# A change to a kernel

A Trainium2 kernel in raw Bass. Each change is traced through the code before it is run; then its result is given, and at the end why.

## The inputs

From the reference program:

~~~python
D_MODEL = 1024
BATCH = 1
SEQ = 512
DEPTH = 2
GRID_W = 64
CTX_LEN = 256
HEAD_DIM = 64
N_Q_HEADS = 8
N_KV_HEADS = 2
GQA_GROUP = N_Q_HEADS // N_KV_HEADS
ATTN_WIDTH = N_Q_HEADS * HEAD_DIM
KV_WIDTH = N_KV_HEADS * HEAD_DIM
CONV_GROUPS = 4
CONV_WIDTH = CONV_GROUPS * 64
CONV_K = 3
FOURIER_GROUPS = 4
FOURIER_GROUP_DIM = 64
FOURIER_WIDTH = FOURIER_GROUPS * FOURIER_GROUP_DIM
N_BRANCHES = 3
D_FF = 4 * D_MODEL
Q_BLOCK = 128
ROPE_THETA = 10000.0
ROPE_HALF = HEAD_DIM // 2
EPS = 1e-6
N_MOD = 6
OFF_B = 0
OFF_C = OFF_B + CONV_WIDTH
OFF_X = OFF_C + CONV_WIDTH
OFF_F = OFF_X + CONV_WIDTH
OFF_Q = OFF_F + FOURIER_WIDTH
OFF_K = OFF_Q + ATTN_WIDTH
OFF_V = OFF_K + KV_WIDTH
OFF_G = OFF_V + KV_WIDTH
IN_WIDTH = OFF_G + N_BRANCHES * D_MODEL
N_EVEN = (DEPTH + 1) // 2
N_ODD = DEPTH // 2
CONF_WIDTH = D_MODEL // 2
CONF_KERNEL = 31
LRU_WIDTH = D_MODEL // 2
LRU_HEADS = 8
LRU_HEAD_DIM = LRU_WIDTH // LRU_HEADS
LRU_CONV = 4
LRU_C = 8.0
AB_OUT = CONF_WIDTH + LRU_WIDTH
def setup_inputs(seed=0):
    out = dict(first_inputs(seed))
    for name, value in second_inputs(seed + 1).items():
        if name != "x":
            out[name + "_2"] = value
    return out
def setup_inputs(seed=0):
    import zlib
    import numpy as np
    out = dict(_drawn_inputs(seed))
    spreads = {}
    factors = {'ctx': 2.874,
     'g_q': 8.0,
     'g_k': 8.0,
     'conf_ln_b_2': 3.896,
     'lru_b_a_2': 22.341,
     'lru_b_x_2': 8.0}
    for name, (base, spread) in spreads.items():
        noise = np.random.default_rng([zlib.crc32(name.encode()), seed]).standard_normal(out[name].shape)
        drawn = base * np.exp(spread * noise) if base else spread * noise
        out[name] = __import__('jax').numpy.asarray(drawn.astype(out[name].dtype))
    for name, factor in factors.items():
        out[name] = (out[name] * factor).astype(out[name].dtype)
    return out
~~~

## The kernel

This version passes the check below. Parts that the changes do not touch are left out, as marked.

~~~python
from contextlib import ExitStack
import numpy as np
import concourse.bass as bass
from concourse import mybir
F32 = mybir.dt.float32
F32R = mybir.dt.float32r
ALU = mybir.AluOpType
ACT = mybir.ActivationFunctionType
AX_X = mybir.AxisListType.X
P = 128
D = 1024
KB = D // P
SEQ = 512
CTX = 256
DEPTH = 2
HEAD = 64
N_HEADS = 8
N_MOD = 6
# ... lines 19 to 21 left out
R = 4
TILE = KB * P
LEAD = 3
# ... lines 25 to 27 left out
Z_B, Z_C, Z_X, Z_F, Z_Q, Z_K = 0, 2, 4, 6, 8, 12
# ... lines 29 to 31 left out
MOD_AT = tuple(u for u in range(60) for _ in range(2 if u % 16 == 4 else 1))
MOD_BUFFERS = 3
assert len(MOD_STEPS) == len(MOD_AT)
def mod_last(i, k):
    return max(n for n, (a, b, _) in enumerate(MOD_STEPS) if (a, b) == (i, k))
# ... lines 37 to 39 left out
HEAD_BLOCKS = (Z_K, Z_Q, Z_Q + 1, Z_Q + 2, Z_Q + 3)
# ... lines 41 to 75 left out
def plan():
    steps, at = [], 0
    def add(kind, n, layer=0, stream="main"):
        nonlocal at
# ... lines 80 to 101 stand in the diff
    add("mix_out", 8, 0)
    add("post_mix", 0, 0)
    add("pre_ffn", 0, 0)
    add("ffn", FFN_TILES, 0)
# ... lines 106 to 116 left out
def stream_tiles(w):
# ... lines 118 to 140 left out
        for kind, i in fill_tiles(layer, stream):
# ... lines 142 to 158 left out
        for first, n in FFN_GROUPS:
# ... lines 160 to 167 left out
    for kind, layer, stream, at in plan()[0]:
        assert at == len(out), (kind, at, len(out))
        if (kind, layer, stream) in MOD_GROUPS:
# ... lines 171 to 175 left out
        if kind == "front":
            for block in FRONT:
                if block == "dft":
                    dft()
                elif block == "mix":
# ... lines 181 to 187 stand in the diff
        elif kind == "merge":
            cols(w["w_in"][layer], 14 * P + 2 * D, 8)
            for m in range(0, KB, 2):
                both = [w["w_attn_out"][layer][:, n * P:(n + 1) * P] for n in (m, m + 1)]
# ... lines 192 to 286 left out
class Counts:
    def __init__(self):
        self.n, self.i, self.per, self.at = {}, None, {}, {}
    def now(self, sem, more=0):
        n = self.n.get(id(sem), 0) + more
        if self.i is not None and id(sem) in self.per:
            return self.i * self.per[id(sem)] + n
        assert self.i is None or n - more == self.at.get(id(sem), 0), "a count that changes in a loop"
        return n
    def next(self, sem, n=1):
        self.n[id(sem)] = self.n.get(id(sem), 0) + n
        return self.now(sem)
# ... lines 299 to 307 left out
def build(nc, ws, vecs, mats, ropes, x_in, ctx_in, bv_in, out, upto=None):
# ... lines 309 to 312 left out
    with ExitStack() as stack:
        def sb(name, shape, dt=F32):
            return stack.enter_context(nc.sbuf_tensor(name, shape, dt))
        def sem(name):
            return stack.enter_context(nc.semaphore(name))
# ... lines 318 to 321 left out
        xc = sb("xc", [P, KB, CTX])
        h_hi = sb("h_hi", [P, KB, SEQ], F32R)
        h_lo = sb("h_lo", [P, KB, SEQ], F32R)
        y_hi = sb("y_hi", [P, KB, SEQ], F32R)
        y_lo = sb("y_lo", [P, KB, SEQ], F32R)
# ... lines 327 to 331 left out
        mod = sb("mod", [P, DEPTH, N_MOD * KB, 2])
        gain = sb("gain", [P, DEPTH, 2, 2, KB])
# ... lines 334 to 348 left out
        bank = [stack.enter_context(nc.psum_tensor(f"bank{i}", [P, SEQ], F32)) for i in range(4, 8)]
        ring = stack.enter_context(nc.psum_tensor("ring", [P, R, SEQ], F32))
        ones, ident, head_ones, rot = (mat[:, i * P:(i + 1) * P] for i in range(4))
# ... lines 352 to 369 left out
        def v(name, i=0):
            return vec[:, VCOL[name][0] + i:VCOL[name][0] + i + 1]
# ... lines 372 to 381 left out
        evac = sem("evac")
        sq_ready = sem("sq_ready")
        ss_ready = sem("ss_ready")
        root_ready = sem("root_ready")
        t_ready = sem("t_ready")
        hi_ready = sem("hi_ready")
        lo_ready = sem("lo_ready")
# ... lines 389 to 406 left out
        s_qn = sem("q_normed")
        s_rot = sem("rotated")
        s_rot_read = sem("rotated_read")
# ... lines 410 to 414 left out
        s_turned = sem("v_turned")
# ... lines 416 to 467 left out
        s_rstd = sem("rstd_ready")
        s_rspread = sem("rstd_spread")
# ... lines 470 to 477 left out
        block = stack.enter_context(nc.Block())
        def length(stream):
            return SEQ if stream == "main" else CTX
        def x_of(stream):
            return x if stream == "main" else xc
        class ModGroups:
            def __init__(self, kind, layer, stream, first):
                self.layer, self.g0, self.n = MOD_GROUPS.get((kind, layer, stream), (0, 0, 0))
# ... lines 486 to 490 left out
            def bank(self, g):
                return ring[:, self.free[g % len(self.free)], :]
            def rows(self, g):
                return z[0:4, Z_X + g % 2, :]
        def summed(kind, layer, stream):
# ... lines 496 to 501 stand in the diff
        def gate_out(i):
            m, branch = M_ORDER[i // 2], i % 2
            return scr[:, m % 2, :] if branch else z[:, m, :]
# ... lines 505 to 556 left out
            t = fl.tiles.index(("mod", 2 * half))
# ... lines 558 to 573 left out
        def square_at(k, first, last=None):
# ... lines 575 to 587 left out
        def grouped(eng, n, first, body, C, per=None, size=R):
# ... lines 589 to 609 left out
        def _(sp):
# ... lines 611 to 635 left out
            for t in range(mid, end):
                load(t, ws[t], t - R + 1)
                for tile in range(N_MOD * KB):
                    before = MOD_AT[mod_last(*divmod(tile - MOD_BUFFERS, KB))] if tile >= MOD_BUFFERS else -LEAD - R
# ... lines 640 to 649 left out
        def _(act):
            C = Counts()
            def split(c, off=0):
                t = c + LEAD
                if isinstance(off, int) and t >= n_tiles:
                    return
                act.wait_ge(loaded[t % R], off * (16 // R) + 16 * (t // R + 1))
                act.wait_ge(tile_done, off + (t + 1))
                nc.scalar.activation(w_hi[:, t % R, :], raw[:, t % R, :], ACT.Copy).then_inc(w_hi_ready, 1)
            def done(c, off=0):
                act.wait_ge(tile_done, off + (c + 1 + R))
# ... lines 661 to 673 left out
            def upper(n, src, dst, bias=None):
                for k in range(n):
                    act.wait_ge(t_ready, C.next(t_ready))
                    if bias is None:
                        nc.scalar.activation(dst(k), src(k), ACT.Copy).then_inc(hi_ready, 1)
                    else:
                        nc.scalar.activation(dst(k), src(k), ACT.Identity, bias=bias(k)).then_inc(hi_ready, 1)
            def column_roots(T, cols=root_cols):
                for tt in range(T // P):
                    nc.scalar.activation(cols[:, tt:tt + 1], bank[tt][:, 0:1], ACT.Sqrt, bias=eps[:, 0:1],
                                         scale=1.0 / D).then_inc(root_ready, 1)
            def root_table():
                nc.scalar.activation(unused_root[:, :], eps[:, 0:1], ACT.Sqrt)
# ... lines 687 to 703 left out
            def ab(first):
# ... lines 705 to 719 left out
                def lru_gates(c):
                    split(c)
                    for b in range(4):
# ... lines 723 to 727 left out
                        nc.scalar.activation(z[:, 8 + b, :], bank[i][:, :], ACT.Tanh, bias=half_ba[:, b:b + 1],
                                             scale=0.5).then_inc(s_gread, 1)
                        nc.scalar.activation(scr[:, b, :], bank[i + 1][:, :], ACT.Tanh, bias=half_bx[:, b:b + 1],
                                             scale=0.5).then_inc(s_gread, 1)
# ... lines 732 to 863 left out
            def step(ins):
                ins.then_inc(act_own, 1)
                act.wait_ge(act_own, C.next(act_own))
# ... lines 867 to 877 left out
            def mlstm(first):
# ... lines 879 to 909 left out
                def v_upper(h):
                    act.wait_ge(s_turned, C.next(s_turned))
                    nc.scalar.activation(v_parts(y_hi, h), turned_bank(h).rearrange("p (t d) -> p t d", d=P), ACT.Copy)\
                        .then_inc(hi_ready, 1)
                def fill(h, n):
# ... lines 915 to 922 left out
                    if t % 2 or h == 7:
                        nc.scalar.activation(z[:, 8 + h, :], fill_bank(h, 1), ACT.Tanh, bias=o_bias[:, h:h + 1],
                                             scale=0.5).then_inc(s_gate_read, 1)
# ... lines 926 to 957 left out
                nc.scalar.activation(small[:, 32:64], bank[1][:, 0:32], ACT.Sqrt, scale=4.0 / P)\
                    .then_inc(root_ready, 1)
                upper(N_HEADS, head_out, lambda k: h_hi[:, k, :])
            def norm(layer, stream, first, part):
# ... lines 962 to 967 left out
                if part:
                    act.wait_ge(ss_ready, C.next(ss_ready))
# ... lines 970 to 979 left out
            def mod_rows(mg, g):
                done(mg.first + 4 * g + 3)
                if g >= 2:
                    act.wait_ge(s_mod_cols, C.now(s_mod_rows) - 1)
                nc.scalar.activation(mg.rows(g), mg.bank(g)[0:4, :], ACT.Copy).then_inc(s_mod_rows, 1)
                C.next(s_mod_rows)
            def v_tile(stream, c):
                T = length(stream)
                split(c)
                done(c)
                nc.scalar.activation(z[:, 13, :T], bank[2][:, :T], ACT.Copy).then_inc(evac, 1)
            def v_upper(stream):
                T = length(stream)
                act.wait_ge(s_turned, C.next(s_turned))
                kt = 0 if stream == "main" else SEQ // P
                nc.scalar.activation(v_hi[:, kt:kt + T // P, :, 0:HEAD].rearrange("p k g d -> p (k g) d"),
                                     bank[3][:, :T].rearrange("p (k d) -> p k d", d=HEAD),
                                     ACT.Copy).then_inc(hi_ready, 1)
            def head_tile(layer, stream, c, n, ss0):
                T, b = length(stream), HEAD_BLOCKS[n]
                split(c)
                done(c)
                g = v(f"gq{layer}" if n else f"gk{layer}")
                if n >= 3:
                    act.wait_ge(ss_ready, ss0 + n - 2)
                nc.scalar.activation(scr[:, (2, 3, 1, 2, 3)[n], :T], ring[:, c % R, :T], ACT.Square).then_inc(sq_ready, 1)
                nc.scalar.activation(z[:, b, :T], ring[:, c % R, :T], ACT.Copy, scale=g).then_inc(evac, 1)
            def head_roots(n, T, ss0):
                act.wait_ge(ss_ready, ss0 + n + 1)
                w = 2 * (T // P)
                nc.scalar.activation(head_root(n, w), bank[0][:, 8 * n:8 * n + w], ACT.Sqrt, bias=eps[:, 0:1],
                                     scale=1.0 / HEAD).then_inc(root_ready, 1)
                act.wait_ge(s_head_rstd, C.next(s_head_rstd))
# ... lines 1013 to 1035 stand in the diff
                done(first + 4)
                for tt in range(T // P):
                    nc.scalar.activation(y_hi[:, 4 + tt, :], bank[tt][:, :], ACT.Copy).then_inc(hi_ready, 1)
                head_tile(layer, stream, first + 5, 2, ss0)
                for c in range(first + 6, first + 6 + nf):
                    split(c)
                done(first + 5 + nf)
                for fb in range(2):
                    nc.scalar.activation(y_hi[:, 2 + fb, :T], bank[fb][:, :T], ACT.Copy).then_inc(hi_ready, 1)
# ... lines 1045 to 1060 left out
            def attention(layer, stream, first):
# ... lines 1062 to 1065 left out
                def fill(i):
                    for t, k in fl.share(i):
# ... lines 1068 to 1072 left out
                        if kind == "gate":
# ... lines 1074 to 1078 left out
                            nc.scalar.activation(gate_out(n)[:, :T], fl.bank(fl.job[t])[:, :], ACT.Tanh,
                                                 scale=0.5)\
                                .then_inc(s_gate_read, 1)
                        elif kind == "mod" and n % 2:
                            done(c)
                            nc.scalar.activation(fl.rows(n // 2), fl.bank(fl.job[t])[0:4, 0:256],
                                                 ACT.Copy).then_inc(s_gate_read, 1)
                def unnormed(h):
# ... lines 1087 to 1089 left out
                    nc.scalar.activation(z[s, Z_Q + b, :T], ps[0:HEAD, :T], ACT.Copy).then_inc(s_on, 1)
                    nc.scalar.activation(scr[r:r + 1, 2 + h // 4, :T], ps[HEAD:HEAD + 1, :T], ACT.Copy)\
                        .then_inc(s_on, 1)
                def shift(h):
                    act.wait_ge(s_mrow, C.next(s_mrow))
                    act.wait_ge(s_q, C.next(s_q, 2))
                    nc.scalar.activation(y_lo[SHIFT:SHIFT + 1, 6 + h % 2, :T], bank[2 + h % 2][0:1, :T], ACT.Copy,
                                         scale=-1.0).then_inc(s_shift, 1)
# ... lines 1098 to 1154 left out
            def merge(layer, stream, first):
                T = length(stream)
                def gate(m):
# ... lines 1158 to 1160 left out
                    nc.scalar.activation(attn_gate(m)[:, :T], ring[:, c % R, :T], ACT.Tanh, scale=0.5).then_inc(evac, 1)
# ... lines 1162 to 1169 left out
                for j in range(4):
                    split(first + KB + j)
                    for m in (2 * j, 2 * j + 1):
                        act.wait_ge(t_ready, C.next(t_ready))
                        nc.scalar.activation(h_hi[:, m, :T], z[:, m, :T], ACT.Copy, scale=0.5).then_inc(hi_ready, 1)
            def ff(layer, stream, first):
                T = length(stream)
                def body(c, u, off):
                    split(c, off)
                    if u % 16 >= KB:
                        return
# ... lines 1181 to 1187 stand in the diff
            for t in range(-LEAD, 0):
                split(t)
            lam = vec[:, VCOL["lru_lam"][0]:VCOL["lru_lam"][0] + 4]
            step(nc.scalar.activation(small[:, 0:4], lam, ACT.Abs))
            nc.scalar.activation(small[:, 4:8], small[:, 0:4], ACT.Exp, scale=-1.0).then_inc(s_lam, 1)
            for n, (kind, layer, stream, first) in enumerate(steps):
                if kind == "mod":
                    mg = ModGroups(kind, layer, stream, first)
                    mod_tiles(mg, mg.share(0, 1))
                elif kind == "roots":
                    act.wait_ge(ss_ready, C.next(ss_ready))
                    column_roots(length(stream), first_roots(stream))
                elif kind == "norm1":
# ... lines 1201 to 1208 stand in the diff
                    merge(layer, stream, first)
                elif kind == "w_o":
                    for c in range(first, first + KB):
                        split(c)
                elif kind == "norm2":
                    norm(layer, stream, first, 3)
# ... lines 1215 to 1233 left out
        def _(pe):
# ... lines 1235 to 1244 left out
            def product(c, T, a_hi, a_lo, blocks=range(KB), o=None, last=True, first_k=0, before=None):
                o = ring[:, c % R, :T] if o is None else o
                for n, k in enumerate(blocks):
                    if before:
                        before(k)
                    m = three(o, *w(c, k), a_hi[:, k, :T], a_lo[:, k, :T], n == 0, n == len(blocks) - 1)
                if last:
                    m.then_inc(tile_done, 1)
            def sums(n, T, lhs, ps):
                for k in range(n):
                    pe.wait_ge(sq_ready, C.next(sq_ready))
                    nc.tensor.matmul(ps(k)[:, :T], lhs, scr[:, k % 2, :T], start=(k == 0), stop=(k == n - 1))\
                        .then_inc(ss_ready, 1)
# ... lines 1258 to 1261 left out
            def column_sums(T, is_summed, at_block):
                for k in range(1 if is_summed else KB):
                    if is_summed:
                        pe.wait_ge(s_acc, C.next(s_acc))
                    else:
                        pe.wait_ge(sq_ready, C.next(sq_ready))
                    src = scr[:, at_block if is_summed else k % 2, :]
                    for tt in range(T // P):
                        m = nc.tensor.matmul(bank[tt][:, 0:1], src[:, tt * P:(tt + 1) * P], ones[:, 0:1],
                                             start=k == 0, stop=is_summed or k == KB - 1)
                    m.then_inc(ss_ready, 1)
            def spread_rstd(T, spread):
                pe.wait_ge(s_rstd, C.next(s_rstd))
                for tt in range(T // P):
                    m = nc.tensor.matmul(spread[:, tt * P:(tt + 1) * P], rstd_cols[:, tt:tt + 1].to_broadcast([P, P]),
                                         ident, start=True, stop=True)
                m.then_inc(s_rspread, 1)
            def blocks_ready(k0):
                return lambda k: pe.wait_ge(lo_ready, k0 + k + 1)
# ... lines 1281 to 1308 left out
            def v_turned(stream, at_post):
                T = length(stream)
                pe.wait_ge(post, at_post)
                for tt in range(T // P):
                    s = slice(tt * P, (tt + 1) * P)
                    m = nc.tensor.matmul(bank[3][:, s], z[:, 13, s], ident, start=True, stop=True)
                m.then_inc(s_turned, 1)
            def head_sums(n, T):
                pe.wait_ge(sq_ready, C.next(sq_ready))
                for tt in range(T // P):
                    m = nc.tensor.matmul(bank[0][:, 8 * n + 2 * tt:8 * n + 2 * tt + 2],
                                         scr[:, (2, 3, 1, 2, 3)[n], tt * P:(tt + 1) * P], head_ones[:, 0:P:HEAD],
                                         start=True, stop=True)
                m.then_inc(ss_ready, 1)
                C.next(root_ready)
            def head_spread(n, T, main, qn0, rot0):
                if main:
                    if n:
                        pe.wait_ge(s_rot_read, rot0 + n)
                    nc.tensor.matmul(bank[3][:, :T], rot, z[:, HEAD_BLOCKS[n], :T], start=True, stop=True)\
                        .then_inc(s_rot, 1)
                pe.wait_ge(s_head_rows, C.next(s_head_rows))
                if n >= 2:
                    pe.wait_ge(s_qn, qn0 + n - 1)
                for tt in range(T // P):
# ... lines 1334 to 1363 stand in the diff
                    s = slice(tt * P, (tt + 1) * P)
                    for fb in range(2):
                        m = three(bank[tt][:, fb * 256:(fb + 1) * 256], y_hi[:, 2 + fb, s], y_lo[:, 2 + fb, s],
# ... lines 1367 to 1404 left out
                pe.wait_ge(s_qn, C.now(s_qn))
# ... lines 1406 to 1580 left out
            def w_o(T, first):
                k0 = C.now(lo_ready)
                C.next(lo_ready, KB)
                def body(c, u, off):
                    ready(c, off)
                    product(c, T, h_hi, h_lo, before=blocks_ready(k0) if u == 0 else None)
                grouped(pe, KB, first, body, C)
            def ff(layer, stream, first):
                T = length(stream)
                k0 = C.now(lo_ready)
                C.next(lo_ready, KB)
                def body(c, u, off):
                    ready(c, off)
                    if u % 16 < KB:
                        product(c, T, h_hi, h_lo, before=blocks_ready(k0) if u % 16 == 0 else None)
                    else:
                        def hidden(k):
                            if u % 16 == KB and k > KB - R:
                                pe.wait_ge(post, off + (c - KB + k + 1 + R))
                        product(c, T, y_hi, y_lo, before=hidden)
                if (layer, stream) == (0, "main"):
                    for u in range(64):
# ... lines 1603 to 1608 stand in the diff
                pe.wait_ge(s_mod_read, mod_last(i, KB - 1) + 1)
                for j in range(KB):
                    for s in range(2 if i < 2 else 1):
                        m = nc.tensor.matmul(mod_sums(i)[:, j, s:s + 1], mod_products(i, s)[:, j * P:(j + 1) * P],
                                             ones[:, 0:1], start=True, stop=True)
                m.then_inc(s_chunk_sum, 1)
            def plain(n, first, a_hi, a_lo, split_first=KB):
                k0 = C.now(lo_ready)
                C.next(lo_ready, split_first)
                def body(c, u, off):
                    ready(c, off)
                    product(c, SEQ, a_hi, a_lo, before=blocks_ready(k0) if u == 0 and split_first else None)
                grouped(pe, n, first, body, C)
            def ab(first):
                k0 = C.now(lo_ready)
# ... lines 1624 to 1706 left out
            def ffn(layer, first):
                k0 = C.now(lo_ready)
                C.next(lo_ready, KB)
                def block(u, k):
# ... lines 1711 to 1745 left out
            def mlstm(first):
                pe.wait_ge(post, first + R)
                gate0, fill0 = C.now(s_gate_read), C.now(s_fill_read)
                def v_turned(h):
                    if h:
                        pe.wait_ge(s_gate_read, gate0 + 2 * h - 1)
                    for tt in range(4):
                        s = slice(tt * P, (tt + 1) * P)
                        m = nc.tensor.matmul(turned_bank(h)[:, s], z[:, 15, s], ident, start=True, stop=True)
                    m.then_inc(s_turned, 1)
# ... lines 1756 to 1849 left out
                pe.wait_ge(s_rstd, C.next(s_rstd))
                for h in range(N_HEADS):
                    if h >= 4:
                        pe.wait_ge(lo_ready, C.now(lo_ready) + h - 3)
# ... lines 1854 to 1857 left out
                    m.then_inc(s_rspread, 1)
# ... lines 1859 to 1862 left out
            for kind, layer, stream, first in steps:
# ... lines 1864 to 1866 left out
                elif kind == "roots":
                    pe.wait_ge(root_ready, C.now(root_ready))
                    column_sums(length(stream), True, summed_at(kind, layer, stream))
                    C.next(root_ready, length(stream) // P)
                elif kind == "norm1":
                    spread_rstd(length(stream), bank[0])
                elif kind in ("norm2", "pre_mix", "post_ffn"):
                    column_norm(length(stream), summed(kind, layer, stream),
                                ring[:, 0, :] if kind == "post_ffn" else bank[0])
# ... lines 1876 to 1884 stand in the diff
                    merge(stream, first)
                elif kind == "w_o":
                    w_o(length(stream), first)
                elif kind == "ab":
                    ab(first)
                elif kind == "mix_out":
                    if layer:
                        plain(8, first, h_hi, h_lo)
# ... lines 1893 to 1907 left out
        def _(dve):
            C = Counts()
            def step(ins, sem=dve_own):
                ins.then_inc(sem, 1)
                dve.wait_ge(sem, C.next(sem))
            def issue(ins, sem=dve_own):
                ins.then_inc(sem, 1)
                return C.next(sem)
            def posted():
                dve.sem_inc(post, 1)
                C.next(post)
            def done(c, off=0):
                dve.wait_ge(tile_done, off + (c + 1 + R))
            def f(ap):
                return ap.bitcast(F32)
            def lower_w(c, off=0):
                t = c + LEAD
                if isinstance(off, int) and t >= n_tiles:
                    return
                u = t % R
                dve.wait_ge(w_hi_ready, off + (t + 1))
                nc.vector.tensor_tensor(w_lo[:, u, :], raw[:, u, :], f(w_hi[:, u, :]), ALU.subtract).then_inc(w_ready, 1)
            def lower(n, src, dst, hi, bias=None, before=None):
                if before:
                    before(0)
                for k in range(n):
                    if before and k + 1 < n:
                        before(k + 1)
                    dve.wait_ge(hi_ready, C.next(hi_ready))
# ... lines 1937 to 1941 left out
            def norm(layer, stream, part):
                T, src, s = length(stream), x_of(stream), int(stream == "ctx")
                normed_parts(T, src, lambda k: gain[:, layer, part // 3, s, k:k + 1],
                             lambda k: mod[:, layer, part * KB + k, s:s + 1], None if part else first_roots(stream))
# ... lines 1946 to 1954 left out
            def normed_parts(T, src, gain_of, shift_of=None, kept=None):
                column_rstd(T, kept)
                l0 = C.now(lo_ready)
                for k in range(KB + 1):
                    if k < KB:
                        if k >= 4:
                            dve.wait_ge(lo_ready, l0 + k - 3)
                        nc.vector.scalar_tensor_tensor(scr[:, k % 4, :T], src[:, k, :T], gain_of(k), bank[0][:, :T],
                                                       ALU.mult, ALU.mult).then_inc(t_ready, 1)
                        C.next(t_ready)
                    if k:
                        n = k - 1
                        dve.wait_ge(hi_ready, C.next(hi_ready))
                        nc.vector.scalar_tensor_tensor(h_lo[:, n, :T], scr[:, n % 4, :T], shift_of(n) if shift_of else 0.0,
                                                       f(h_hi[:, n, :T]), ALU.add, ALU.subtract).then_inc(lo_ready, 1)
# ... lines 1970 to 2007 left out
            def z_tile(c):
                lower_w(c)
                dve.wait_ge(evac, C.next(evac))
                posted()
            def v_lower(stream):
                T = length(stream)
                kt = 0 if stream == "main" else SEQ // P
                dve.wait_ge(hi_ready, C.next(hi_ready))
                step(nc.vector.tensor_tensor(v_lo[:, kt:kt + T // P, :, 0:HEAD].rearrange("p k g d -> p (k g) d"),
                                             bank[3][:, :T].rearrange("p (k d) -> p k d", d=HEAD),
                                             f(v_hi[:, kt:kt + T // P, :, 0:HEAD].rearrange("p k g d -> p (k g) d")),
                                             ALU.subtract), lo_ready)
            def head_rstds(n, T):
# ... lines 2021 to 2028 stand in the diff
                    step(nc.vector.tensor_tensor(b, b, z[:, 14, :T], ALU.mult))
# ... lines 2030 to 2059 stand in the diff
                for tt in range(T // P):
                    dve.wait_ge(hi_ready, C.next(hi_ready))
                    step(nc.vector.tensor_tensor(y_lo[:, 4 + tt, :], bank[tt][:, :], f(y_hi[:, 4 + tt, :]),
                                                 ALU.subtract), lo_ready)
                posted()
                z_tile(first + 5)
                for c in range(first + 6, first + 6 + nf):
                    lower_w(c)
                    done(c)
                    posted()
                for fb in range(2):
                    dve.wait_ge(hi_ready, C.next(hi_ready))
# ... lines 2072 to 2226 left out
            def merge(stream, first):
# ... lines 2228 to 2240 left out
                def low(m):
                    dve.wait_ge(hi_ready, C.next(hi_ready))
# ... lines 2243 to 2246 left out
                lower(4, lambda k: z[:, Z_Q + k, :T], lambda k: y_lo[:, 4 + k, :T], lambda k: y_hi[:, 4 + k, :T],
                      before=normed)
# ... lines 2249 to 2270 left out
            def w_o(layer, stream, first):
                T = length(stream)
                step(nc.vector.memset(scr[:, 2, :T], 0.0))
                def body(c, u, off):
                    lower_w(c, off)
                    add_squares(residual(c, u, off, off, layer, stream, 2), T)
                grouped(dve, KB, first, body, C, {post: R, dve_own: 2 * R})
                squares_done()
            def ff(layer, stream, first):
                T = length(stream)
                def mod_step(u):
                    for n in range(len(MOD_STEPS)):
                        if MOD_AT[n] == u:
# ... lines 2284 to 2290 left out
                            else:
                                dve.wait_ge(s_mod_read, n - 1 if i < 2 else n)
                                ins = nc.vector.scalar_tensor_tensor(o, mod_weights(tile), c_col, o, ALU.mult, ALU.add)
                            ins.then_inc(s_mod_read, 1)
# ... lines 2295 to 2300 stand in the diff
                    step(nc.vector.tensor_tensor(mod[:, 1, i * KB:(i + 1) * KB, 0:n], mod_sums(i)[:, :, 0:n],
                                                 vec[:, b0:b0 + KB].rearrange("p (j o) -> p j o", o=1)
                                                 .to_broadcast([P, KB, n]), ALU.add))
                    if i in (1, 4):
                        gains(1, i // 3, n)
                def body(c, u, off, between=None):
                    m = u % 16
                    lower_w(c, off)
                    if between:
                        between()
                    if m < KB:
                        dve.wait_ge(evac, C.next(evac))
# ... lines 2313 to 2325 left out
            def post_norm(gain_of):
                column_rstd(SEQ)
                for k in range(KB + 1):
# ... lines 2329 to 2332 left out
                    if k:
                        dve.wait_ge(dve_own, C.now(dve_own) - (1 if k < KB else 0))
                        nc.vector.tensor_tensor(x[:, k - 1, :], x[:, k - 1, :], z[:, k - 1, :], ALU.add).then_inc(s_x, 1)
                        C.next(s_x)
                dve.wait_ge(s_x, C.now(s_x))
            def mix_out(layer, first):
                for u in range(KB):
                    if layer or u:
                        lower_w(first + u)
                    dve.wait_ge(evac, C.next(evac))
# ... lines 2343 to 2349 left out
            def passed(n, first):
                def body(c, u, off):
                    lower_w(c, off)
                    dve.wait_ge(evac, C.next(evac))
                    posted()
                grouped(dve, n, first, body, C, {evac: R, post: R})
            def ab(first):
                def lower_tile(n):
                    lower_w(first + n)
                def recurrent(b):
                    dve.wait_ge(post, first + b + 1 + R)
                    o = xv[:, b, :]
                    for back in range(4):
# ... lines 2363 to 2365 left out
                        else:
                            ins = nc.vector.scalar_tensor_tensor(o[:, back:], z[:, 8 + b, 0:SEQ - back], w_col,
# ... lines 2368 to 2385 left out
                def taps(b, start, stop):
                    o = z[:, 4 + b, :]
                    for n in range(start, stop):
# ... lines 2389 to 2393 left out
                        else:
                            dve.wait_ge(dve_own, written[b])
                            ins = nc.vector.scalar_tensor_tensor(o[:, back:], z[:, b, 0:SEQ - back], w_col, o[:, back:],
# ... lines 2397 to 2598 left out
            def mlstm(first):
# ... lines 2600 to 2644 left out
                def v_lower(h):
                    dve.wait_ge(hi_ready, C.next(hi_ready))
                    issue(nc.vector.tensor_tensor(v_parts(y_lo, h), turned_bank(h).rearrange("p (t d) -> p t d", d=P),
                                                  f(v_parts(y_hi, h)), ALU.subtract), s_fill_read)
# ... lines 2649 to 2733 left out
            for kind, layer, stream, first in steps:
                if kind == "mod":
# ... lines 2736 to 2744 left out
                    for k in range(KB):
                        add_squares(x[:, k, :], SEQ, k == 0)
                        lower_w(first + 5 + k)
# ... lines 2748 to 2750 left out
                elif kind == "roots":
                    C.next(root_ready, length(stream) // P)
                elif kind == "norm1":
                    norm(layer, stream, 0)
                elif kind == "norm2":
# ... lines 2756 to 2763 stand in the diff
                    merge(stream, first)
                elif kind == "w_o":
                    w_o(layer, stream, first)
                elif kind == "pre_mix":
                    normed_parts(SEQ, x, lambda k: v(f"pre_mix{layer}", k))
# ... lines 2769 to 2803 left out
~~~

## The check

Each version is built for the chip and then run in the instruction-level simulator with its race detector on. The run must end, and the outputs must be finite and agree with the reference within bounds. A version can fail by a data race, a semaphore race, a deadlock, NaN or inf, wrong values, a read of memory that it has not written, or a refusal by the build. The simulator fills memory that was never written with NaN and refuses most reads of bytes that still belong to an earlier tile.

## Change 1, to the kernel above

~~~diff
--- before.py
+++ after.py
@@ -80,22 +80,22 @@
         steps.append((kind, layer, stream, at))
         at += n + 4 * MOD_GROUPS.get((kind, layer, stream), (0, 0, 0))[2]
     def block(layer, stream):
-        add("norm1", 0, layer, stream)
+        if layer == 0:
+            add("norm1", 0, layer, stream)
         add("front", 15 + mix_tiles(stream), layer, stream)
         add("attn", len(fill_tiles(layer, stream)), layer, stream)
         add("merge", 12, layer, stream)
         add("w_o", 8, layer, stream)
         add("norm2", 0, layer, stream)
         add("ff", 64, layer, stream)
-        if layer == 0:
+        if stream == "ctx":
             add("roots", 0, 1, stream)
     add("mod", 0, 0)
     add("roots", 0, 0, "ctx")
     add("roots", 0, 0, "main")
     block(0, "ctx")
     block(0, "main")
-    add("norm1", 0, 1, "ctx")
-    add("z_kv", 2, 1, "ctx")
+    add("kv_norm1", 2, 1, "main")
     block(1, "main")
     add("pre_mix", 0, 0)
     add("ab", 17 + 2 * 4)
@@ -181,7 +181,7 @@
                     mix(SEQ if stream == "main" else CTX)
                 else:
                     cols(w["w_in"][layer], block * P, 1)
-        elif kind == "z_kv":
+        elif kind == "kv_norm1":
             cols(w["w_in"][layer], 12 * P, 2)
         elif kind == "attn":
             fill(layer, stream)
@@ -496,6 +496,13 @@
             return kind in ("roots", "norm2", "post_mix", "post_ffn") or (kind, layer) == ("pre_mix", 0)
         def first_roots(stream):
             return small[:, 56:60] if stream == "main" else small[:, 60:64]
+        CTX_BLOCKS = {**{56 + k: (k,) for k in range(6)}, 62: (6, 7)}
+        CTX_LOWS = {**{57 + k: (k,) for k in range(5)}, 62: (5, 6), 63: (7,)}
+        def ctx_normed(k):
+            return z[:, k // 2 % 2, k % 2 * CTX:(k % 2 + 1) * CTX]
+        def ctx_shift(k):
+            return mod[:, 1, k:k + 1, 1:2].rearrange("p a b -> p (a b)")
+        CTX_K, ctx_k_square = Z_B, z[:, Z_B + 1, :CTX]
         def summed_at(kind, layer, stream):
             return 0 if (kind, layer, stream) == ("roots", 0, "ctx") else 2
         root_cols, rstd_cols = small[:, 48:52], small[:, 52:56]
@@ -1013,23 +1020,17 @@
                 nc.scalar.activation(scr[:, 0, :w * HEAD].rearrange("p (g d) -> p g d", d=HEAD),
                                      head_rstd(n, w).rearrange("p (g o) -> p g o", o=1).to_broadcast([P, w, HEAD]),
                                      ACT.Copy).then_inc(s_head_rows, 1)
-            def z_kv(layer, stream, first):
-                T = length(stream)
-                ss0 = C.now(ss_ready)
-                head_tile(layer, stream, first, 0, ss0)
-                v_tile(stream, first + 1)
-                head_roots(0, T, ss0)
-                v_upper(stream)
-                C.next(ss_ready)
             def front(layer, stream, first):
                 T, nf = length(stream), mix_tiles(stream)
-                ss0 = C.now(ss_ready)
                 def z_tile(c, block):
                     split(c)
                     done(c)
                     nc.scalar.activation(z[:, block, :T], ring[:, c % R, :T], ACT.Copy).then_inc(evac, 1)
                 z_tile(first, Z_F)
                 z_tile(first + 1, Z_F + 1)
+                if layer:
+                    kv_tail()
+                ss0 = C.now(ss_ready)
                 head_tile(layer, stream, first + 2, 0, ss0)
                 head_tile(layer, stream, first + 3, 1, ss0)
                 split(first + 4)
@@ -1181,7 +1182,31 @@
                     done(c, off)
                     act.wait_ge(post, off + (c - 1 + R))
                     nc.scalar.activation(scr[:, u % 2, :T], ring[:, c % R, :T], ACT.Relu).then_inc(evac, 1)
-                grouped(act, 64, first, body, C, size=16)
+                if (layer, stream) != (0, "main"):
+                    grouped(act, 64, first, body, C, size=16)
+                    return
+                for u in range(64):
+                    body(first + u, u, 0)
+                    for k in CTX_BLOCKS.get(u, ()):
+                        if k == 0:
+                            done(first + 55)
+                        upper(1, lambda _: ctx_normed(k), lambda _: h_hi[:, k, :CTX], lambda _: ctx_shift(k))
+            def kv_norm1(first):
+                root_table()
+                split(first)
+                act.wait_ge(ss_ready, C.next(ss_ready))
+                column_roots(SEQ)
+                done(first)
+                nc.scalar.activation(ctx_k_square, ring[:, first % R, :CTX], ACT.Square).then_inc(sq_ready, 1)
+                nc.scalar.activation(z[:, CTX_K, :CTX], ring[:, first % R, :CTX], ACT.Copy, scale=v("gk1")).then_inc(evac, 1)
+                norm(1, "main", first, 0)
+                done(first + 1)
+                nc.scalar.activation(z[:, 13, :CTX], ring[:, (first + 1) % R, :CTX], ACT.Copy).then_inc(evac, 1)
+                split(first + 1)
+            def kv_tail():
+                head_roots(0, CTX, C.now(ss_ready))
+                v_upper("ctx")
+                C.next(ss_ready)
             act.wait_ge(s_vec, 16)
             act.wait_ge(consts, 1)
             nc.scalar.activation(c_act[:, :], vec[:, 0:16], ACT.Silu).then_inc(s_silu, 1)
@@ -1201,8 +1226,8 @@
                     norm(layer, stream, first, 0)
                 elif kind == "front":
                     front(layer, stream, first)
-                elif kind == "z_kv":
-                    z_kv(layer, stream, first)
+                elif kind == "kv_norm1":
+                    kv_norm1(first)
                 elif kind == "attn":
                     attention(layer, stream, first)
                 elif kind == "merge":
@@ -1334,30 +1359,41 @@
                     t = slice(tt * P, (tt + 1) * P)
                     m = nc.tensor.matmul(bank[1 + n % 2][:, t], scr[:, 0, t], ident, start=True, stop=True)
                 m.then_inc(s_rspread, 1)
-            def z_kv(layer, stream, first):
-                T, main = length(stream), stream == "main"
+            def kv_norm1(first):
                 k0 = C.now(lo_ready)
                 C.next(lo_ready, KB)
                 ready(first)
-                product(first, T, h_hi, h_lo, before=blocks_ready(k0))
+                product(first, CTX, h_hi, h_lo, before=blocks_ready(k0))
+                column_sums(SEQ, True, 2)
+                C.next(root_ready, SEQ // P)
                 ready(first + 1)
-                product(first + 1, T, h_hi, h_lo, o=bank[2][:, :T])
-                head_sums(0, T)
-                v_turned(stream, first + 2 + R)
-                head_spread(0, T, main, C.now(s_qn), C.now(s_rot_read))
+                product(first + 1, CTX, h_hi, h_lo)
+                spread_rstd(SEQ, bank[0])
+            def kv_tail(first):
+                pe.wait_ge(sq_ready, C.next(sq_ready))
+                for tt in range(CTX // P):
+                    m = nc.tensor.matmul(bank[0][:, 2 * tt:2 * tt + 2], ctx_k_square[:, tt * P:(tt + 1) * P],
+                                         head_ones[:, 0:P:HEAD], start=True, stop=True)
+                m.then_inc(ss_ready, 1)
+                C.next(root_ready)
+                v_turned("ctx", first + R)
+                head_spread(0, CTX, False, 0, 0)
                 C.next(lo_ready)
-                C.next(s_qn)
-            def front(stream, first):
+            def front(layer, stream, first):
                 T, nf, main = length(stream), mix_tiles(stream), stream == "main"
-                k0, qn0, rot0 = C.now(lo_ready), C.now(s_qn), C.now(s_rot_read)
+                k0, qn0, rot0 = C.now(lo_ready), C.now(s_qn) + (1 if layer else 0), C.now(s_rot_read)
                 C.next(lo_ready, KB)
                 def z_tile(c, before=None):
                     ready(c)
                     product(c, T, h_hi, h_lo, before=before)
                 z_tile(first, blocks_ready(k0))
                 z_tile(first + 1)
+                if layer:
+                    kv_tail(first)
                 z_tile(first + 2)
                 z_tile(first + 3)
+                if layer:
+                    pe.wait_ge(s_qn, C.next(s_qn))
                 pe.wait_ge(lo_ready, C.next(lo_ready, 2))
                 ready(first + 4)
                 for tt in range(T // P):
@@ -1603,6 +1639,8 @@
                         body(first + u, u, 0)
                         for i in summed_after(u):
                             mod_sum(i)
+                        if u == 52:
+                            spread_rstd(CTX, bank[0])
                 else:
                     grouped(pe, 64, first, body, C, size=16)
             def mod_sum(i):
@@ -1876,9 +1914,9 @@
                 elif kind == "post_mix":
                     mixed_norm(layer)
                 elif kind == "front":
-                    front(stream, first)
-                elif kind == "z_kv":
-                    z_kv(layer, stream, first)
+                    front(layer, stream, first)
+                elif kind == "kv_norm1":
+                    kv_norm1(first)
                 elif kind == "attn":
                     attention(layer, stream, first)
                 elif kind == "merge":
@@ -2021,8 +2059,8 @@
                 w = 2 * (T // P)
                 dve.wait_ge(root_ready, C.next(root_ready))
                 nc.vector.reciprocal(head_rstd(n, w), head_root(n, w)).then_inc(s_head_rstd, 1)
-            def head_normed(n, T, main):
-                b = z[:, HEAD_BLOCKS[n], :T]
+            def head_normed(n, T, main, block=None):
+                b = z[:, HEAD_BLOCKS[n] if block is None else block, :T]
                 if main:
                     dve.wait_ge(s_rot, C.next(s_rot))
                     issue(nc.vector.tensor_tensor(z[:, 13, :T], bank[3][:, :T], z[:, 15, :T], ALU.mult), s_rot_read)
@@ -2030,30 +2068,35 @@
                     step(nc.vector.tensor_tensor(b, b, z[:, 13, :T], ALU.add))
                 dve.wait_ge(s_rspread, C.next(s_rspread))
                 step(nc.vector.tensor_tensor(b, b, bank[1 + n % 2][:, :T], ALU.mult), s_qn)
-            def key_parts(stream):
+            def key_parts(stream, block=Z_K):
                 T = length(stream)
                 c0 = 0 if stream == "main" else SEQ
                 cols = slice(c0, c0 + T)
-                step(nc.vector.tensor_copy(y_hi[:, 0, :T], z[:, Z_K, :T]))
-                step(nc.vector.tensor_tensor(y_lo[:, 0, :T], z[:, Z_K, :T], f(y_hi[:, 0, :T]), ALU.subtract))
+                step(nc.vector.tensor_copy(y_hi[:, 0, :T], z[:, block, :T]))
+                step(nc.vector.tensor_tensor(y_lo[:, 0, :T], z[:, block, :T], f(y_hi[:, 0, :T]), ALU.subtract))
                 for g in range(2):
                     s = slice(g * HEAD, (g + 1) * HEAD)
                     issue(nc.vector.tensor_copy(k_pair[0:HEAD, g, cols], f(y_hi[s, 0, :T])))
                     issue(nc.vector.tensor_copy(k_one[0:HEAD, g, cols], f(y_hi[s, 0, :T])))
                     step(nc.vector.tensor_copy(k_pair[HEAD:P, g, cols], f(y_lo[s, 0, :T])))
-            def z_kv(stream, first):
-                T, main = length(stream), stream == "main"
-                z_tile(first)
+            def kv_norm1(first):
+                lower_w(first)
+                normed_parts(SEQ, x, lambda k: gain[:, 1, 0, 0, k:k + 1], lambda k: mod[:, 1, k:k + 1, 0:1].rearrange("p a b -> p (a b)"))
+                dve.wait_ge(evac, C.next(evac))
+                posted()
                 z_tile(first + 1)
-                head_rstds(0, T)
-                v_lower(stream)
-                head_normed(0, T, main)
-                key_parts(stream)
+            def kv_tail():
+                head_rstds(0, CTX)
+                v_lower("ctx")
+                head_normed(0, CTX, False, CTX_K)
+                key_parts("ctx", CTX_K)
             def front(layer, stream, first):
                 T, nf, main = length(stream), mix_tiles(stream), stream == "main"
                 for fb in range(2):
                     z_tile(first + fb)
                     both(z[:, Z_F + fb, :T], y_hi[:, 2 + fb, :T], y_lo[:, 2 + fb, :T])
+                if layer:
+                    kv_tail()
                 z_tile(first + 2)
                 z_tile(first + 3)
                 lower_w(first + 4)
@@ -2295,6 +2338,27 @@
                     for i in range(N_MOD):
                         if u - 1 in [a for a in range(64) if i in summed_after(a)]:
                             mod_added(i)
+                    if u == 50:
+                        dve.wait_ge(root_ready, C.now(root_ready))
+                        nc.vector.reciprocal(rstd_cols[:, :CTX // P], first_roots("ctx")[:, :CTX // P]).then_inc(s_rstd, 1)
+                        C.next(s_rstd)
+                    if u == 56:
+                        dve.wait_ge(s_rspread, C.next(s_rspread))
+                    blocks, lows = CTX_BLOCKS.get(u, ()), CTX_LOWS.get(u, ())
+                    for n in range(2):
+                        for k in blocks[n:n + 1]:
+                            ctx_block(k)
+                        for k in lows[n:n + 1]:
+                            ctx_low(k)
+                def ctx_block(k):
+                    if k >= 4:
+                        dve.wait_ge(lo_ready, C.now(lo_ready))
+                    issue(nc.vector.scalar_tensor_tensor(ctx_normed(k), xc[:, k, :], gain[:, 1, 0, 1, k:k + 1],
+                                                         bank[0][:, :CTX], ALU.mult, ALU.mult), t_ready)
+                def ctx_low(k):
+                    dve.wait_ge(hi_ready, C.next(hi_ready))
+                    issue(nc.vector.scalar_tensor_tensor(h_lo[:, k, :CTX], ctx_normed(k), ctx_shift(k), f(h_hi[:, k, :CTX]),
+                                                         ALU.add, ALU.subtract), lo_ready)
                 def mod_added(i):
                     dve.wait_ge(s_chunk_sum, i + 1)
                     b0, n = VCOL["b_mod1"][0] + i * KB, 2 if i < 2 else 1
@@ -2756,8 +2820,8 @@
                     norm(layer, stream, 3)
                 elif kind == "front":
                     front(layer, stream, first)
-                elif kind == "z_kv":
-                    z_kv(stream, first)
+                elif kind == "kv_norm1":
+                    kv_norm1(first)
                 elif kind == "attn":
                     attention(layer, stream, first)
                 elif kind == "merge":
~~~

### Trace

1. Inventory, in diff order.
 - Plan: layer-1 `norm1` steps and `z_kv` go. `kv_norm1` (2 tiles) comes in, and `roots` stays after the ctx block only.
 - `stream_tiles`: rename, same two column tiles.
 - Helpers: `CTX_BLOCKS`, `CTX_LOWS`, `ctx_normed` (z blocks 0-1 as four 256-column slots), `ctx_shift`, `CTX_K` (z block 0), `ctx_k_square` (z block 1).
 - ACT: `z_kv` removed; `front` gains `kv_tail`, with `ss0` taken later; layer-0 main `ff` is unrolled with eight `upper` calls; `kv_norm1` is new.
 - PE: `kv_norm1`, `kv_tail`, an extra `s_qn` wait, and `spread_rstd(CTX, bank[0])` at u=52.
 - DVE: block arguments on `head_normed` and `key_parts`, `kv_norm1`, `kv_tail`, ctx reciprocal at u=50, blocks and lows at u=56..63.

2. Plan. Block(0, ctx) ends with its ctx roots, written to `small[:, 60:64]`; the old plan also kept them there across block(0, main). The main roots move into `kv_norm1`, which uses `small[:, 48:52]`. Tile count stays 2, so the `at == len(out)` assertion holds. Any SP code keyed on a step name is left out.

3. Ctx rstd. DVE at u=50 waits `root_ready` at its current count and writes two `rstd_cols`. Is an old reader alive? The norm2 spread was observed through `s_rspread` before the normed blocks. PE at u=52 waits `s_rstd`, writes `bank[0][:, :256]` and increments `s_rspread`. DVE takes that count at u=56. The DVE increment precedes everything at u=51 and needs no later PE tile, so there is no cycle.

4. Slots, by hand.
 - u=56: block 0 into slot 0.
 - u=57: block 1, low 0.
 - u=60: block 4 reuses slot 0. It waits `lo_ready` at `C.now`, which covers lows 0..2, so slot 0 is free; low 3 follows.
 - u=61: block 5, low 4; slot 1 was freed by low 1.
 - u=62: block 6, low 5, block 7, low 6. Block 7 reuses slot 3, freed by low 3.
 - u=63: low 7.
 ACT's `upper(k)` read is covered because low k waits `hi_ready` for k.

5. Could ACT and DVE block each other here? ACT at u=56 does `split`, `done(first + 55)`, then waits t_ready 0. DVE at u=56 needs that split's `w_hi_ready`, already issued. At u=62 low 6 needs upper 6, which needs only block 6, issued before it. ACT's split(62) waits for tile 61, whose operands were lowered at u=58 and whose ring slot was freed by tile 57's post. The chain goes forward.

6. `h_hi[:, k, :CTX]` is overwritten while PE still works. The last tiles reading h are u=48..55. `done(first + 55)` is `tile_done >= first+56+R`, and matmuls complete in program order, so those reads are over. Later tiles read y. `h_lo` is written after `hi_ready`, which inherits the order. Shift and gain come from `mod_added(0)` and `(1)`: the shift add is a `step`, and ACT reads it after `t_ready`. Exactly where `summed_after` places chunks 0 and 1, and which banks `mod_sums` and which storage `mod_products` use, is left out.

7. Operands. `ctx_shift(k)` collapses two size-1 dimensions to [P, 1]; `gain[:, 1, 0, 1, k:k+1]` is [P, 1]. The block op reads SBUF `xc` and PSUM `bank[0]`, one PSUM tensor, which is legal. ACT bias is a [P, 1] pointer.

8. `kv_norm1` counts. PE `k0` starts after the eight norm2 lows, so product(first) waits for the eight ctx lows. Then `column_sums` writes column 0 of banks 0-3. Is `bank[0]` still read by ctx block 7? Low 7 needs hi 7, which needs t_ready 7, so that read is finished. `scr[:, 2]` is released through `s_acc`. The removed `root_ready` wait guarded earlier root reads; norm2's reciprocals and spread already cover those.

9. ACT then does roots, `done(first)`, square into z block 1 and key copy into z block 0. Both overlap old ctx slots, but product(first) could finish only after all lows. ACT's `norm` next overwrites `h_hi` at full width. Does product(first+1) still read it? DVE's first t_ready follows `s_rspread`, attached to a matmul behind product(first+1) on PE, so the read has ended.

10. Deadlock check for that step. PE product(first+1) uses weights lowered at first-2 and a ring slot posted long before. DVE defers the evac wait until after `normed_parts`; ACT issued that evac before `norm`. ACT's late `split(first + 1)` feeds only DVE's `z_tile(first + 1)`, which comes after the norm. PE waits for neither. Forward progress holds.

11. Front, layer 1. PE z_tile(first) waits the eight main lows, so `bank[0]` is free for the key sums. `v_turned("ctx", first + R)` waits for the post of tile first-1, the value tile in z13. ACT sees `ss_ready`, writes roots, waits `s_head_rstd`, writes `scr[:, 0]`, then runs `v_upper`. DVE runs `head_rstds`, `v_lower`, `head_normed`: the same order. PE's spread waits `s_head_rows`. No wait closes a circle.

12. Front counts. DVE increments `lo_ready` in `v_lower`; PE adds 1 in `kv_tail` before the existing 2, so the final target includes all three if `both` adds two, as the old wait implies. `qn0` gains 1 for the ctx key, and PE's single `C.next(s_qn)` matches `head_normed`. `ss0` is taken after `kv_tail`'s `C.next(ss_ready)`. `sq_ready` has one increment in `kv_norm1` and one wait in `kv_tail`.

13. Tile first+4 writes all four banks. Does it hit bank 1 or 3 while DVE reads? The new `pe.wait_ge(s_qn, C.next(s_qn))` stands before it, and that increment follows `v_lower` and the bank-1 multiply. ACT's reads of banks 0 and 3 precede those. `key_parts` reads z block 0 after `s_qn`; the front's first tiles go elsewhere, and tile first+4 can be posted only after `key_parts`. Where the B tile lands is left out.

14. The Trainium skill's PSUM page says two engines on one bank and quadrant collide, even at different columns. The riskiest access is therefore `bank[0]` read by DVE during u=56..62 beside `mod_sums`; the printed lines give no overlap. For the h overwrite, the closing line is `done(first + 55)`. Every printed count, slot and bank handover closes, so the forecast is a pass, with residual risk in the left-out mod storage and SP waits.

Verdict before the run: it passes the check (chance of passing: 77 in 100).

### Result

The version passed the check. It also gave the right result on a Trainium2 chip.

## Why change 1 passed

A near version deadlocked:

~~~text
DeadlockException: Deadlock detected!
simulate(): machine quiescent with 16 timeline(s) still parked — deadlock:
  Core 0: DVE waits for ACT, ACT waits for DVE.
  The program has branches, so an instruction said to be still to come may never run.
  Core 0: DVE is stuck at I-22296 (TensorTensor, kernel.py:1967): w_hi_ready (Sem109) is 297 and must be >= 298. ACT I-2208 (Activation, kernel.py:665) would add 1, but comes 3 instructions after I-2203, where ACT is stuck; 268 more instructions would add to it.
[cut]
~~~

From that version to this one (the hunks that bear on the fault; 5 others are left out):

~~~diff
--- before.py
+++ after.py
@@ -1028,8 +1028,8 @@
                     nc.scalar.activation(z[:, block, :T], ring[:, c % R, :T], ACT.Copy).then_inc(evac, 1)
                 z_tile(first, Z_F)
+                z_tile(first + 1, Z_F + 1)
                 if layer:
                     kv_tail()
                 ss0 = C.now(ss_ready)
-                z_tile(first + 1, Z_F + 1)
                 head_tile(layer, stream, first + 2, 0, ss0)
                 head_tile(layer, stream, first + 3, 1, ss0)
~~~

The riskiest place is the tail of the context key inside layer 1's `front`. ACT's `kv_tail` reaches `head_roots`, which waits on `s_head_rstd`. DVE gives that increment only in its own `kv_tail`, after the loop over `z_tile(first + fb)`. The second of those calls begins with `lower_w`, which waits on `w_hi_ready` from ACT's `split(first + 1)`.

The line that keeps this right is ACT's `z_tile(first + 1, Z_F + 1)`, placed before `if layer: kv_tail()`. Its split and evac are issued before ACT can park on DVE, so all three engines reach the tail after both Fourier tiles.

The near version placed that line after `kv_tail()`. Its message shows DVE at the `w_lo` subtraction with `w_hi_ready` at 297 instead of 298. The missing increment is ACT's I-2208, 3 instructions after I-2203, where ACT is stuck. I-2203 is likely the activation held by the `s_head_rstd` wait, since the message names only DVE's semaphore. PE does not take part: its key sums wait for neither that split nor that evac.

The deciding rule comes from the code: an in-order engine must issue what its partner needs to reach the awaited increment before it waits for that increment. The message confirms it.

The trace in hindsight. The forecast was right. Step 11 decided the place where the near version broke, and it is incomplete. It matched the order inside `kv_tail` and ended "No wait closes a circle", but did not set ACT's `split(first + 1)` against DVE's `lower_w(first + 1)` before the tail. Step 5 made that check at u=56 and u=62, and step 10 made it for `kv_norm1`.

Steps 2, 6, 13 and 14 left doubts about unseen SP code, the mod storage and banks, and where the B tile lands. Step 12 guessed that `both` adds two. The pass and the right result on the chip show no failure from any of these.

To carry over. When a helper that waits on another engine is inserted between per-tile steps, compare its place in each engine's tile sequence. Check that the first engine's `split` for every tile the partner lowers before its own half of the helper is issued before the wait.
